# A change to a kernel

A Trainium2 kernel in raw Bass. Each change is traced through the code before it is run; then its result is given, and at the end why.

## The inputs

From the reference program:

~~~python
D_MODEL = 1024
BATCH = 1
SEQ = 512
DEPTH = 1
HEAD_DIM = 64
ATT_WIDTH = D_MODEL // 2
RWKV_WIDTH = D_MODEL - ATT_WIDTH
ATT_HEADS = ATT_WIDTH // HEAD_DIM
RWKV_HEADS = RWKV_WIDTH // HEAD_DIM
MIX_WIDTH = ATT_WIDTH + RWKV_WIDTH
DILATED_PATTERNS = ((128, 1), (512, 4), (2048, 16))
DECAY_LORA = 64
AAA_LORA = 64
GATE_LORA = 128
SHIFT_WIDTH = 3 * RWKV_WIDTH + DECAY_LORA + AAA_LORA + GATE_LORA
IN_WIDTH = 3 * ATT_WIDTH + SHIFT_WIDTH
PEER_N_KEYS = 128
PEER_N_EXPERTS = PEER_N_KEYS * PEER_N_KEYS
PEER_HEADS = 8
PEER_KEY_DIM = 256
PEER_TOPK = 16
PEER_TOKEN_BLOCK = 128
NORM_EPS = 1e-6
LNX_EPS = 64e-5
MASK_VALUE = -1e30
RET_W = 3 * D_MODEL // 8
RET_HEADS = RET_W // HEAD_DIM
HGRN_W = 3 * D_MODEL // 8
HGRN_HEADS = HGRN_W // HEAD_DIM
HGRN_DK = HEAD_DIM
GLA_W = D_MODEL // 4
GLA_HEADS = GLA_W // HEAD_DIM
GLA_DK = HEAD_DIM // 2
GLA_QK = GLA_HEADS * GLA_DK
GLA_GATE_RANK = 16
GLA_TAU = 16.0
D_MIX = RET_W + HGRN_W + GLA_W
CHUNK = 64
ROPE_BASE = 10000.0
def setup_inputs(seed=0):
    out = dict(first_inputs(seed))
    for name, value in second_inputs(seed + 1).items():
        if name != "x":
            out[name + "_2"] = value
    return out
def setup_inputs(seed=0):
    import zlib
    import numpy as np
    out = dict(_drawn_inputs(seed))
    spreads = {}
    factors = {'norm1_g': 4.017,
     'q_norm_g': 8.0,
     'k_norm_g': 8.0,
     'w_decay_up': 6.894,
     'k_k': 3.93,
     'k_a': 3.237,
     'lnx_g': 8.0,
     'lnx_b': 8.0,
     'norm2_g': 8.0,
     'peer_w_query': 3.061,
     'peer_sub_keys1': 3.006,
     'peer_sub_keys2': 3.229,
     'peer_u': 3.38,
     'peer_v': 3.004,
     'norm_mix_2': 5.812,
     'norm_ffn_2': 6.405,
     'ret_norm_2': 8.0,
     'hgrn_norm_2': 8.0,
     'gla_ba_2': 8.0,
     'gla_norm_2': 8.0,
     'router_group_b_2': 8.0,
     'router_expert_b_2': 34.868,
     'norm_final_2': 8.861}
    for name, (base, spread) in spreads.items():
        noise = np.random.default_rng([zlib.crc32(name.encode()), seed]).standard_normal(out[name].shape)
        drawn = base * np.exp(spread * noise) if base else spread * noise
        out[name] = jnp.asarray(drawn.astype(out[name].dtype))
    for name, factor in factors.items():
        out[name] = (out[name] * factor).astype(out[name].dtype)
    return out
~~~

## The kernel

This version passes the check below. Parts that the changes do not touch are left out, as marked.

~~~python
from contextlib import ExitStack
import math
import numpy as np
import concourse.bass as bass
from concourse import mybir
ALU = mybir.AluOpType
ACT = mybir.ActivationFunctionType
AX = mybir.AxisListType
F32 = mybir.dt.float32
F32R = mybir.dt.float32r
I32 = mybir.dt.int32
U32 = mybir.dt.uint32
P = 128
S = 512
TT = S // P
D = 1024
KD = D // P
HD = 64
# ... lines 19 to 28 left out
MOE_UNITS = (2 * KD * D_EXPERT + D_EXPERT // P * D) // MOE_UNIT
# ... lines 30 to 45 left out
RC = 64
RLEVELS = [2, 4, 8, 16, 32]
MIX_LEVELS = [1, 2, 4, 8, 16, 32]
def constant_tables():
# ... lines 50 to 70 left out
    masked = np.where(count > 0, dist, 1e30)
# ... lines 72 to 100 left out
class Core:
# ... lines 102 to 105 left out
        self.bank = [ctx.enter_context(nc.psum_tensor(f"bank{i}", [P, S], F32)) for i in range(8)]
# ... lines 107 to 110 left out
    def sems(self, ctx, *names):
        held = ExitStack()
        found = []
        for name in names:
            n = self.names[name] = self.names.get(name, 0) + 1
            found.append(held.enter_context(self.nc.semaphore(name if n == 1 else f"{name}_{n}")))
        ctx.callback(self.retire, found, held)
        return found if len(found) > 1 else found[0]
# ... lines 119 to 152 left out
        self.core, self.items, self.issued = core, items, 0
# ... lines 154 to 171 left out
def tiled(ap, n):
    return ap.unsqueeze(1).to_broadcast([ap.shape[0], n, ap.shape[1]])
def allocate(core):
    nc = core.nc
    core.x = core.sb("x", [P, KD, S])
    core.vec = core.sb("vec", [P, NVEC])
    core.ident = core.sb("ident", [P, P])
    core.ones = core.sb("ones", [P, P])
    core.headones = core.sb("headones", [P, P])
    core.cond = core.sb("cond", [P, 2 * KD])
    core.mod = core.sb("mod", [P, 12 * KD])
    core.gain = core.sb("gain", [P, 4 * KD])
    core.root = core.sb("root", [P, S])
    core.h_rows = nc.dram_tensor("h_rows_kept", (S, D), F32, kind="Internal").ap()
    core.answered = nc.dram_tensor("answered", (2 * S, D), F32, kind="Internal").ap()
def stage_load(core, m):
    nc = core.nc
    with ExitStack() as st:
        in_loaded = core.sems(st, "in_loaded")
# ... lines 191 to 203 left out
class Modulation:
    SLOTS, SUMS, BANK = 3, 3, 5
    ITEMS, NEEDED = 24, 4
    def __init__(self, core, st):
        self.core, self.issued = core, 0
        self.w = core.sb("mod_w", [P, self.SLOTS, KD, S], ctx=st)
        self.acc = core.sb("mod_acc", [P, self.SUMS, 2, S], ctx=st)
        self.weighed, self.acc_ready, self.summed, self.added = core.sems(st, "mod_weighed", "mod_acc_ready", "mod_summed", "mod_added")
# ... lines 212 to 242 left out
        core = self.core
# ... lines 244 to 255 left out
def stage_norm(core, out, gain, shift):
    nc, x, total = core.nc, core.x, core.bank[0]
    with ExitStack() as st:
        rms = core.sb("rms", [P, S], ctx=st)
        squared, summed, rooted, scaled, shifted = core.sems(
# ... lines 261 to 295 left out
def stage_front(core, first, plan, h, m):
    nc, ring, x = core.nc, core.ring, core.x
    units = [(i, kind) + tile for i, (kind, tiles) in enumerate(tiles_of(core, first, plan)) for tile in tiles]
# ... lines 299 to 302 left out
    with ExitStack() as st:
        rms = core.root
        bank_full, emptied, squared, summed, logged, inverted, scaled, shifted = core.sems(
# ... lines 306 to 375 left out
def stage_project(core, first, plan, rhs, only_dve=False, norm=None, root=None, router=None, ahead=None):
# ... lines 377 to 383 left out
    with ExitStack() as st:
        r_hi, r_lo = [core.sb(n, [P, KD, S], F32R, ctx=st) for n in ("rhs_hi", "rhs_lo")]
        w_hi, w_lo = [core.sb(n, [P, CH, S], F32R, ctx=st) for n in ("w_hi", "w_lo")]
        r_upper, r_split, w_upper, w_split, chunk_used, act_emptied, dve_emptied = core.sems(
            st, "r_upper", "r_split", "w_upper", "w_split", "chunk_used", "act_emptied", "dve_emptied")
        low_summed, high_summed = core.sems(st, "low_rows_summed", "high_rows_summed")
        bank_full, scaled, shifted, squared, summed, logged = core.sems(st, "bank_full", "norm_scaled", "shifted", "squared", "norm_summed", "logged")
# ... lines 391 to 408 left out
        with nc.Block() as block:
# ... lines 410 to 423 left out
            def _(act):
                def upper(i, k):
# ... lines 426 to 430 left out
                    act.activation(w_hi[:, c % CH, 0:w.shape[2]], w[:, k, :], ACT.Copy).then_inc(w_upper, 1)
                def row(k):
# ... lines 433 to 436 left out
                    act.activation(r_hi[:, k, :], rhs[:, k, :], ACT.Copy).then_inc(r_upper, 1)
# ... lines 438 to 470 left out
            def _(dve):
# ... lines 472 to 490 left out
                if root is not None:
                    for to, of in ((4, 5), (6, 7)):
                        dve.wait_ge(squared, of + 1)
                        dve.tensor_tensor(rhs[:, to, :], rhs[:, to, :], rhs[:, of, :], ALU.add).then_inc(high_summed, 1)
# ... lines 495 to 499 left out
            def _(pool):
# ... lines 501 to 503 left out
                if root is not None:
                    pool.wait_ge(squared, 4)
                    for to, of in ((0, 1), (2, 3)):
                        pool.tensor_tensor(rhs[:, to, :], rhs[:, to, :], rhs[:, of, :], ALU.add).then_inc(low_summed, 1)
# ... lines 508 to 557 left out
def stage_attention(core, qk, v, att):
    nc, bank = core.nc, core.bank
# ... lines 560 to 563 left out
    with ExitStack() as st:
# ... lines 565 to 570 left out
        bias_loaded = core.sems(st, *[f"bias_loaded{j}" for j in range(BIASES)])
        scored, biased, topped, raised, turned, copied, mixed, inverse, scaled, out_turned, stored = core.sems(
            st, "scored", "biased", "topped", "raised", "turned", "copied", "att_mixed", "inverse", "scaled", "out_turned", "stored")
        half_rows = lambda h: slice(HD * h, HD * h + HD)
        score_bank = lambda u: bank[u % SCORES]
        turn_bank = lambda u: bank[4 + u % 2]
        with nc.Block() as block:
# ... lines 578 to 588 left out
            def _(pe):
# ... lines 590 to 598 left out
                def turn(u):
                    pe.wait_ge(raised, u + 1)
                    if u >= 2:
                        pe.wait_ge(copied, u - 1)
                    for j in range(TT):
                        mm = pe.transpose(turn_bank(u)[:, j * P:j * P + P], score[:, u % SCORES, j * P:j * P + P], core.ident[:, :])
                    mm.then_inc(turned, 1)
# ... lines 606 to 614 left out
                def turn_out(p):
# ... lines 616 to 637 left out
            def _(dve):
# ... lines 639 to 646 left out
                for u, (h, i) in enumerate(UNITS):
                    dve.wait_ge(scored, u // 2 + 1)
                    dve.wait_ge(bias_loaded[h % BIASES], 16 * (h // BIASES + 1))
                    if u >= SCORES:
                        dve.wait_ge(turned, u - SCORES + 1)
# ... lines 652 to 661 left out
            def _(act):
                def copy_turned(u):
                    act.wait_ge(turned, u + 1)
                    if u >= 2:
                        act.wait_ge(mixed, u - 1)
                    act.activation(probT[:, u % 2, :, :], turn_bank(u)[:, :].rearrange("p (j t) -> p j t", j=TT), ACT.Copy).then_inc(copied, 1)
                def store(p):
                    act.wait_ge(out_turned, p + 1)
                    act.activation(att[:, p, :], bank[7][:, :], ACT.Copy).then_inc(stored, 1)
# ... lines 671 to 708 left out
        core = Core(nc, dram, ctx)
# ... lines 710 to 714 left out
        core.ring = WeightRing(core, cuts(dram["w_in"], IN1) + cuts(dram["w_out"], [512] * 2)
                               + cuts(dram["w_query"], [512] * 4) + [in2[i] for i in IN2_ORDER]
                               + cuts(dram["w_out2"], [512] * 2))
# ... lines 718 to 739 left out
def stage_shifted(core, first, h, zr, qk, m):
    nc, ring = core.nc, core.ring
    N = 14
    with ExitStack() as st:
# ... lines 744 to 747 left out
        stay_ready, gains_ready, bank_full, stayed, left, emptied = core.sems(
            st, "stay_ready", "gains_ready", "bank_full", "stayed", "left", "emptied")
        squared, summed, logged, inverted, normed = core.sems(st, "squared", "summed", "logged", "inverted", "normed")
# ... lines 751 to 754 left out
        with nc.Block() as block:
# ... lines 756 to 781 left out
            def _(act):
# ... lines 783 to 785 left out
                for u in range(N):
# ... lines 787 to 796 left out
                    act.activation(zr[:, u, :], core.bank[u % NB][:, :], ACT.Copy, scale=stay[:, u:u + 1]).then_inc(stayed, 1)
# ... lines 798 to 836 left out
def stage_rwkv_inputs(core, zr, sig, a, kk, sel, restart):
    nc = core.nc
    with ExitStack() as st:
# ... lines 840 to 842 left out
        lora_zeroed, loaded, restart_loaded, squashed, bank_full, emptied, made, squared, kk_full, clamped, logged, inverted = core.sems(
            st, "lora_zeroed", "lora_loaded", "restart_loaded", "squashed", "bank_full", "emptied", "kk_made", "squared", "kk_full", "clamped", "logged",
            "inverted")
        UNITS = [(d, f, which) for d in range(2) for f in range(4) for which in range(2)]
        NB = 4
        with nc.Block() as block:
# ... lines 849 to 861 left out
            def _(act):
                act.activation(low[0:HD, :], zr[0:HD, 12, :], ACT.Tanh).then_inc(squashed, 1)
                act.activation(low[HD:P, :], zr[HD:P, 12, :], ACT.Copy).then_inc(squashed, 1)
# ... lines 865 to 867 left out
                for u, (d, f, which) in enumerate(UNITS):
                    act.wait_ge(bank_full, u + 1)
                    dest, bias = (sig, "w_decay0") if which == 0 else (a, "a_gate0")
# ... lines 871 to 878 left out
            def _(pe):
# ... lines 880 to 885 left out
                for u, (d, f, which) in enumerate(UNITS):
                    if u >= NB:
                        pe.wait_ge(emptied, u - NB + 1)
                    pe.matmul(core.bank[u % NB][:, :], lora[:, which, d * S + f * P:d * S + f * P + P], low[:, :],
# ... lines 890 to 904 left out
def stage_rwkv_scan(core, zr, sig, a, kk, sel, restart, mixed):
    nc, bank = core.nc, core.bank
    R, K, V = 0, 4, 8
    ROUNDS, NC, NL = 8, S // RC, len(RLEVELS)
    PAIRS = ROUNDS // 2
    lam = NEG_LOG_DECAY
    with ExitStack() as st:
        masks = core.sb("rwkv_masks", [P, 2 * (2 + NL), RC], ctx=st)
        picks = core.sb("rwkv_picks", [P, 6, RC], U32, ctx=st)
        eye = core.sb("rwkv_eye", [P, RC], ctx=st)
        total = core.sb("rwkv_total", [P, NC], ctx=st)
        step = core.sb("rwkv_step", [P, 2, NC], ctx=st)
        held = core.sb("rwkv_held", [P, 2, HD], ctx=st)
        work = core.sb("rwkv_work", [P, 21, S], ctx=st)
        lent = core.ring.slots[:, :, :].rearrange("p r (j t) -> p (r j) t", t=S)
        own = [work[:, i, :] for i in range(21)]
# ... lines 921 to 926 stand in the diff
        m_rb, m_rk = [lent[0], own[19]], [lent[1], own[20]]
        e1, e2, inv, invT, ka, xs = lent[2:8]
        tri, inv0, invT0 = lent[8:10], lent[10:12], lent[12:14]
        off = [lent[14:14 + NL], lent[14 + NL:14 + 2 * NL]]
        bonus, rstd, gate = [[of[:, f, :] for f in range(PAIRS)] for of in (a, sig, kk)]
        g_up, gate_in = sig[:, 4, :], sig[:, 5, :]
        centre = core.sb("centre", [P, P], ctx=st)
        cols = core.sb("out_cols", [P, PAIRS, 2], ctx=st)
        (g_loaded, gate_raised, gate_plus, gate_squashed, centre_made, cols_made, y_centred, squared, sq_summed, rooted, inverted, rated, bonus_scaled,
# ... lines 936 to 941 stand in the diff
            "rw_xs_full", "rw_xs_out", "rw_z_full", "rw_z_out", "rw_w_full", "rw_w_out", "rw_end_full", "rw_end_out", "rw_gain_out",
            "rw_u_full", "rw_u_out", "rw_s_full", "rw_state_out", "rw_held_out", "rw_y_full", "rw_y_copied", "rw_y_added")
        rev_of = lambda n: n % 2
        pair_of = lambda n: n // 2
        early_late = lambda n: (1, 0) if rev_of(n) else (0, 1)
        order = lambda n: list(range(NC))[::-1] if rev_of(n) else list(range(NC))
        half_rows = lambda j: slice(HD * j, HD * j + HD)
        units = lambda ap: ap.rearrange("p (u t) -> p u t", t=RC)
        chunk = lambda ap, c, h: ap[half_rows(h), c * RC:c * RC + RC]
        mask_of = lambda n, j: masks[:, rev_of(n) * (2 + NL) + j, :]
        pick_of = lambda n, j: tiled(picks[:, rev_of(n) * 3 + j, :], 2 * TT)
# ... lines 953 to 959 stand in the diff
        C_BANK, S3_BANK = (bank[2], bank[3], bank[1], bank[4]), bank[5]
        SIDE = (("centre", 0), ("centre", 1), ("bonus", 0), ("bonus", 1), ("centre", 2), ("sum", 0), ("sum", 1), ("bonus", 2), ("sum", 2),
# ... lines 962 to 972 left out
        with nc.Block() as block:
            @block.sync
            def _(sp):
                core.clear_used(sp)
                sp.dma_start(masks[:, :, :], core.dram["rw_masks"]).then_inc(tables, 16)
                sp.dma_start(picks[:, :, :], core.dram["rw_picks"]).then_inc(tables, 16)
# ... lines 979 to 982 left out
                sp.wait_ge(end_full, 3 * ROUNDS)
# ... lines 984 to 986 left out
            def _(dve):
                def prelude(n, part):
                    f, d = pair_of(n), rev_of(n)
# ... lines 990 to 995 left out
                    elif part == 1:
# ... lines 997 to 1001 left out
                    elif part == 2:
# ... lines 1003 to 1005 left out
                        dve.tensor_tensor(step[:, n % 2, 0:NC - 1], total[:, 0:NC - 1], total[:, 1:NC], ALU.add).then_inc(summed, 1)
                        dve.tensor_scalar(kappa, a[:, 4 * d + f, :], sel[:, f, 0:1], sel[:, f, 1:2], ALU.mult, ALU.add).then_inc(summed, 1)
                        dve.wait_ge(summed, at + 6)
                        dve.tensor_tensor(kappa, kappa, zr[:, K + f, :], ALU.mult).then_inc(summed, 1)
                    elif part == 3:
                        dve.wait_ge(raised, 4 * n + 1)
                        dve.scalar_tensor_tensor(out=alpha, in0=kk[:, f, :], scalar=-1.0, in1=p_prev, op0=ALU.mult, op1=ALU.mult).then_inc(ops_dve, 1)
                    elif part == 4:
                        dve.wait_ge(ops_pool, 2 * n + 1)
                        dve.wait_ge(raised, 4 * n + 3)
                        dve.tensor_tensor(beta, beta, p_inv, ALU.mult).then_inc(ops_dve, 1)
# ... lines 1017 to 1032 stand in the diff
                    dve.wait_ge(z_full, 2 * NL * n + 2 * l + h + 1)
                    if n < 2 and h == 0:
                        dve.wait_ge(eyes, (5 + l if n else l) + 1)
                    to = columns(off[n % 2][l][:, h * 4 * RC:(h + 1) * 4 * RC], m, early).rearrange("p (i b) w -> p i b w", i=TT)
                    ps = compact(z_bank[h][:, 0:2 * RC], m).rearrange("p (i b) w -> p i b w", i=TT)
                    one = columns(mask_of(n, 2 + l), m, early).unsqueeze(1).to_broadcast([P, TT, RC // (2 * m), m])
                    dve.tensor_tensor(to, ps, one, ALU.mult).then_inc(z_out, 1)
                def chain(n, hs):
# ... lines 1041 to 1056 left out
                    else:
                        dve.wait_ge(u_full, 7 * n + k)
                        dve.tensor_tensor(u_sb[:, mine], U_BANK[:, 0:HD], y0[:, mine], ALU.add).then_inc(u_out, 1)
                        if k < NC - 1:
# ... lines 1061 to 1063 left out
                def gains(n):
                    dve.wait_ge(end_full, 3 * n + 3)
                    dve.wait_ge(raised, 4 * n + 4)
                    part = slice(1, NC) if rev_of(n) else slice(0, NC - 1)
                    dve.tensor_tensor(units(gain)[:, part, :], units(bank[END_BANK[2]][:, :])[:, part, :], repeat(step[:, n % 2, 0:NC - 1], HD),
                                      ALU.mult).then_inc(gain_out, 1)
                def add_y(n):
                    if n >= 0 and rev_of(n):
                        y = mixed[:, 4 + pair_of(n), :]
                        dve.wait_ge(y_full, n + 1)
                        dve.wait_ge(y_copied, n // 2 + 1)
                        dve.tensor_tensor(y, Y_BANK[:, :], y, ALU.add).then_inc(y_added, 1)
# ... lines 1076 to 1101 left out
                for t in (tri[0], inv0[0], invT0[0]):
                    dve.tensor_copy(units(t), tiled(eye[:, :], 2 * TT)).then_inc(gram_out, 1)
                prelude(0, 3)
                prelude(0, 4)
                for t in (tri[1], inv0[1], invT0[1]):
                    dve.tensor_copy(units(t), tiled(eye[:, :], 2 * TT)).then_inc(gram_out, 1)
                dve.wait_ge(gram_out, 6)
                for n in range(ROUNDS):
                    ahead = n + 1 < ROUNDS
# ... lines 1111 to 1132 left out
                for hs in range(14):
                    chain(ROUNDS - 1, hs)
# ... lines 1135 to 1138 left out
                add_y(ROUNDS - 1)
# ... lines 1140 to 1151 left out
            def _(pool):
                def rates(n):
                    d, f = rev_of(n), pair_of(n)
                    if n >= 1:
                        pool.wait_ge(z_full, 2 * NL * (n - 1) + 1)
                    pool.tensor_tensor(beta, a[:, 4 * d + f, :], kk[:, f, :], ALU.mult).then_inc(ops_pool, 1)
                def reads(n):
# ... lines 1159 to 1161 left out
                    pool.tensor_tensor(rho[n % 2], zr[:, R + pair_of(n), :], p_at, ALU.mult).then_inc(ops_pool, 1)
                rates(0)
                reads(0)
                pool.wait_ge(tables, 48)
# ... lines 1166 to 1171 stand in the diff
                def bonus_of(f):
                    pool.wait_ge(bonus_scaled, f + 1)
                    pool.tensor_tensor(bonus[f], bonus[f], zr[:, K + f, :], ALU.mult).then_inc(keyed, 1)
                    pool.wait_ge(keyed, f + 1)
                    pool.tensor_tensor(bonus[f], bonus[f], zr[:, R + f, :], ALU.mult).then_inc(weighed, 1)
# ... lines 1177 to 1182 stand in the diff
                        bonus_of(pair_of(n) - 1)
                bonus_of(PAIRS - 1)
# ... lines 1185 to 1192 left out
            def _(act):
                def decays(n, part):
                    at, prev, sign = (e2, e1, lam) if rev_of(n) else (e1, e2, -lam)
# ... lines 1196 to 1201 left out
                    else:
                        act.activation(p_inv, at, ACT.Exp, scale=-sign).then_inc(raised, 1)
                        act.wait_ge(summed, 7 * n + 5)
                        act.activation(step[:, n % 2, 0:NC - 1], step[:, n % 2, 0:NC - 1], ACT.Exp, scale=-0.5 * lam).then_inc(raised, 1)
                def copy_y(n):
                    if n >= 0 and not rev_of(n):
                        act.wait_ge(y_full, n + 1)
                        act.activation(mixed[:, 4 + pair_of(n), :], Y_BANK[:, :], ACT.Copy).then_inc(y_copied, 1)
# ... lines 1210 to 1219 left out
                    act.activation(rstd[f], ps[:, :], ACT.Sqrt, scale=1.0 / HD, bias=64e-5).then_inc(rooted, 1)
                decays(0, 0)
# ... lines 1222 to 1230 stand in the diff
                        for h in range(2):
                            whole = slice(h * 4 * RC, (h + 1) * 4 * RC)
                            act.wait_ge(w_full, 2 * NL * n + 2 * l + h + 1)
                            if l == 0:
                                act.activation(inv[:, whole], w_bank[h][:, 0:4 * RC], ACT.Copy).then_inc(w_out, 1)
                                act.activation(invT[:, whole], w_bank[h][:, 4 * RC:8 * RC], ACT.Copy).then_inc(w_out, 1)
                            else:
                                if l < NL - 1:
                                    act.activation(columns(inv[:, whole], m, early), compact(w_bank[h][:, 0:2 * RC], m), ACT.Copy).then_inc(w_out, 1)
                                act.activation(columns(invT[:, whole], m, late), compact(w_bank[h][:, 4 * RC:6 * RC], m), ACT.Copy).then_inc(w_out, 1)
                        if l == 1 and rev_of(n):
                            scale_bonus(pair_of(n))
                        if l in (1, 2) and n + 1 < ROUNDS:
# ... lines 1244 to 1248 left out
                    for j, to in enumerate((ahat, y0)):
                        act.wait_ge(end_full, 3 * n + j + 1)
                        act.activation(to, bank[END_BANK[j]][:, :], ACT.Copy).then_inc(end_out, 1)
                act.activation(core.root[:, 0:1], core.ones[:, 0:1], ACT.Sqrt)
                for what, f in SIDE:
                    if what == "centre":
                        square(f)
                    elif what == "sum":
                        take_root(f, side_bank((what, f)))
                    elif what == "bonus":
                        act.wait_ge(b_summed, f + 1)
                        act.activation(bonus[f], side_bank((what, f))[:, :], ACT.Copy).then_inc(b_copied, 1)
                    else:
                        act.wait_ge(g_full, f + 1)
                        act.activation(gate[f], side_bank((what, f))[:, :], ACT.Copy).then_inc(g_copied, 1)
# ... lines 1264 to 1266 left out
            def _(pe):
                def turn(n, j):
                    f = pair_of(n)
                    src = (zr[:, V + f, :], alpha, beta, kappa)[j]
                    if j >= 1:
                        pe.wait_ge(ops_dve, 3 * n + j)
                    if n >= 1:
                        if j == 2:
                            pe.wait_ge(end_out, 2 * n)
                        elif j == 3:
                            pe.wait_ge(gain_out, n)
                    for c in range(NC):
                        for h in range(2):
# ... lines 1280 to 1300 stand in the diff
                        c = q * TT + i
                        for h in range(2):
                            if half is None:
                                mm = pe.matmul(chunk(out, i, h), chunk(lhs, c, h), chunk(rhs, c, h), start=True, stop=True)
                            else:
                                mm = pe.matmul(compact(out[half_rows(h), i * RC // 2:(i + 1) * RC // 2], m), chunk(lhs, c, h),
                                               columns(chunk(rhs, c, h), m, half), start=True, stop=True)
                    return mm
                def z_products(n, l):
# ... lines 1310 to 1316 stand in the diff
                def w_products(n, l):
                    early, late = early_late(n)
                    m = RLEVELS[l]
                    was_t = invT0[n % 2] if l == 0 else invT
                    for q in range(2):
# ... lines 1322 to 1325 left out
                            pe.wait_ge(w_out, W_ALL * n + W_INVT(l - 1, q))
                        if l < NL - 1:
                            part_product(w_bank[q][:, 0:4 * RC], was_t, off[n % 2][l], m, None if l == 0 else early, q)
# ... lines 1329 to 1335 stand in the diff
                    mm.then_inc(end_full, 1)
                    pe.wait_ge(xs_out, n + 1)
                    for c in range(NC):
                        for h in range(2):
                            mm = pe.matmul(chunk(bank[END_BANK[1]], c, h), chunk(invT, c, h), chunk(xs, c, h), start=True, stop=True)
# ... lines 1341 to 1347 stand in the diff
                        return
                    k = (hs + 1) // 2
                    c = order(n)[k]
                    if hs % 2 == 0:
# ... lines 1352 to 1355 left out
                        for h in range(2):
                            mm = pe.matmul(chunk(S_BANK, 0, h), chunk(betaN[n % 2], c, h), chunk(u_sb if k else y0, c, h), start=True, stop=True)
                        mm.then_inc(s_full, 1)
                    else:
                        pe.wait_ge(state_out, 7 * n + k)
                        for h in range(2):
                            mm = pe.matmul(chunk(U_BANK, 0, h), chunk(ahat, c, h), chunk(states, k, h), start=True, stop=True)
                        mm.then_inc(u_full, 1)
                def y_of_chunk(n, k):
                    c = order(n)[k]
# ... lines 1366 to 1372 stand in the diff
                    return mm
                def y_products(n, ks):
                    if n < 0:
# ... lines 1376 to 1381 stand in the diff
                        mm = y_of_chunk(n, k)
                    if NC - 1 in ks:
# ... lines 1384 to 1390 stand in the diff
                        chain(n - 1, 4 + g)
                    xs_products(n)
                    chain(n - 1, 9)
                    for l in range(NL):
# ... lines 1395 to 1397 left out
                        else:
                            y_products(n - 1, range(3 * (l - 2), min(3 * (l - 2) + 3, NC)))
# ... lines 1400 to 1406 left out
                def side(i):
                    what, f = SIDE[i]
                    if what == "centre":
                        if f == 0:
                            pe.wait_ge(centre_made, 1)
                        if f == 2:
                            pe.wait_ge(gain_out, ROUNDS)
# ... lines 1414 to 1423 left out
                    elif what == "bonus":
# ... lines 1425 to 1431 left out
                n, last = ROUNDS - 1, PAIRS - 1
                for hs in range(14):
                    chain(n, hs)
# ... lines 1435 to 1440 stand in the diff
                y_of_chunk(n, NC - 1).then_inc(y_full, 1)
                pe.wait_ge(y_added, PAIRS)
                pe.matmul(C_BANK[last][:, :], centre[:, :], mixed[:, 4 + last, :], start=True, stop=True).then_inc(y_centred, 1)
                sum_squares(last, S3_BANK)
def stage_residual(core, first, src, gate, router=None):
# ... lines 1446 to 1453 left out
class TopKeys:
    LOWEST = -3.0e38
    PARTS = 16
    def __init__(self, core, st, sc, idx, gates, scratch, iota):
        self.sc, self.idx, self.gates, self.iota = sc, idx, gates, iota
        self.step, self.gate, self.near_ready, self.near_raised, self.head_ready = core.sems(
# ... lines 1460 to 1472 left out
    def part_of_head(self, dve, g, part):
# ... lines 1474 to 1510 left out
        elif part == 1:
            first_max(two(self.row), two(self.val))
        elif part == 2:
# ... lines 1514 to 1568 left out
    units = [q0(0), ("turn", 0, 0), ("turn", 0, 1), s0(0), q0(1), s0(1), q3(0), q3(1), s3(0), q3(2), s3(1)]
# ... lines 1570 to 1575 left out
def stage_peer(core, first, mixed):
    nc, bank, x, ring = core.nc, core.bank, core.x, core.ring
# ... lines 1578 to 1585 left out
    units, EARLY = query_units()
# ... lines 1587 to 1597 left out
    earlier = {n: mine[i - 1] if i else None for mine in users for i, n in enumerate(mine)}
    landed = {n: 16 * (i + 1) for mine in users for i, n in enumerate(mine)}
    with ExitStack() as st:
# ... lines 1601 to 1618 left out
        (keys_loaded, iota_loaded, pool_gate, scaled, shifted, slot_free, dotted, gelued, weighed, diagonal, y_copied, y_turned, x_added, bank_full,
         act_emptied, squared, summed, rooted, gelu_loaded) = core.sems(st, *names)
# ... lines 1621 to 1645 left out
        with nc.Block() as block:
# ... lines 1647 to 1669 left out
            def _(dve):
# ... lines 1671 to 1689 left out
                for n in range(N):
                    (t, column), j = divmod(n, HK), n % DEPTH
                    if column == 0 and t >= 1:
                        dve.wait_ge(act_emptied, at_unit[("turn", t, 1)] + 1)
# ... lines 1694 to 1711 left out
            def _(act):
                def copy_block(t):
# ... lines 1714 to 1716 left out
                    for half in range(2):
                        act.activation(y[:, half * S:half * S + S], bank[2 * (t % 2) + half][:, :], ACT.Copy).then_inc(y_copied, 1)
# ... lines 1719 to 1727 left out
                def copy_unit(u):
# ... lines 1729 to 1731 left out
                    act.activation(dest(u), shaped(u), ACT.Copy).then_inc(act_emptied, 1)
# ... lines 1733 to 1780 left out
            def _(pe):
# ... lines 1782 to 1829 left out
                def turn(u):
                    _, i, g = units[u]
                    pe.wait_ge(shifted, KD * (2 if i else 1))
                    for j in range(4):
                        mm = pe.transpose(unit_bank(u)[:, j * P:j * P + P], h2[:, 4 * g + j, i * P:i * P + P], core.ident[:, :])
                    return mm
# ... lines 1836 to 1884 left out
        stage_project(core, first, plan, mixed, norm=(core.gain[:, 16:24], core.mod[:, 48:56]), ahead=ahead)
# ... lines 1886 to 1893 left out
class MixerAhead:
# ... lines 1895 to 1905 left out
    def __init__(self, core, st, zt, zg, mixed):
        self.core, self.zt, self.zg = core, zt, zg
# ... lines 1908 to 1913 left out
        self.turned = [mixed[:, i, :] for i in range(6)]
        self.keys = zg[:, 3:6, :]
        (self.angles_loaded, self.wa_loaded, self.rot_loaded, self.restart_loaded, self.step_sem, self.lb_shift, self.lb_raised, self.sig_done, self.floored,
         self.u_full, self.u_biased, self.u_abs, self.u_logged, self.q_raised, self.reduced, self.turned_angle, self.logged, self.low_logged,
         self.sine_done, self.cosine_done, self.rot_full, self.rot_added) = core.sems(
# ... lines 1919 to 1935 left out
        core, zg, keys, logs, low, u = self.core, self.zg, self.keys, self.logs, self.low, self.u
# ... lines 1937 to 1969 left out
    def on_vector(self, dve, c, r_split, emptied_by):
        core, zg, zt, keys, logs, low, u, lb = self.core, self.zg, self.zt, self.keys, self.logs, self.low, self.u, self.lb
# ... lines 1972 to 2033 left out
        if 48 <= c < 51 or 54 <= c < 57:
# ... lines 2035 to 2038 left out
            dve.tensor_tensor(self.turned[i], zt[:, i, :], sin, ALU.mult).then_inc(self.sine_done, 1)
# ... lines 2040 to 2052 left out
    def on_tensor(self, pe, c, act_emptied, n_act):
        bank = self.core.bank
# ... lines 2055 to 2060 left out
        for i in range(6):
            if c == self.ROT_AT[i]:
# ... lines 2063 to 2067 left out
                pe.matmul(bank[self.ROT_BANK[i]][:, :], self.rot[:, :], self.turned[i], start=True, stop=True).then_inc(self.rot_full, 1)
# ... lines 2069 to 2072 left out
def stage_mixer(core, zt, zg, v, mixed, lent, ahead):
    nc, bank = core.nc, core.bank
    NC, NL = S // RC, len(MIX_LEVELS)
    GATED, GLA, RET, UNITS = 3, 3, 4, 7
    with ExitStack() as st:
        picks = core.sb("mix_picks", [P, 1 + NL, RC], U32, ctx=st)
# ... lines 2079 to 2095 left out
        (loaded, v_first, v_last, zeroed, gates_raised, summed, upper, lower, dec_raised, ends_raised, q_ready, k_ready, qe_ready, ke_ready,
         scored, merged, ke_turned, ke_copied, kv_full, stated, y_full, y_copied, squared, rms_full, rms_logged, rms_raised, scaled, gated,
         totals_spread, picks_loaded) = core.sems(
# ... lines 2099 to 2112 left out
        half_rows = lambda j: slice(HD * j, HD * j + HD)
        quarter = lambda j: slice(32 * j, 32 * j + 32)
        units = lambda ap: ap.rearrange("p (u t) -> p u t", t=RC)
        chunk = lambda ap, c, r: ap[r, c * RC:c * RC + RC]
        SQUARE_BANKS = [4, 5, 0, 1, 2, 4, 5, 0]
        Y_BANKS = lambda g, n: bank[5] if n else bank[7]
# ... lines 2119 to 2122 left out
        with nc.Block() as block:
            @block.sync
            def _(sp):
# ... lines 2126 to 2133 left out
                sp.dma_start(picks[:, :, :], core.dram["mix_picks"]).then_inc(picks_loaded, 16)
# ... lines 2135 to 2145 left out
            def _(act):
# ... lines 2147 to 2150 left out
                def ends(g):
# ... lines 2152 to 2158 left out
                    act.activation(total[g % 2][:, :, 1:NC], tiled(cum[g % 2][:, 2 * RC - 1:S:RC], HD), ACT.Exp).then_inc(ends_raised, 1)
                def copy_keys(g):
                    for n in pairs(g):
# ... lines 2162 to 2164 left out
                        to = keN[g % 2]
                        act.activation(to[:, n * width:(n + 1) * width], ps[:, 0:width], ACT.Copy).then_inc(ke_copied, 1)
                def copy_rows(g):
                    for n in pairs(g):
                        j = rows_to(g) + n
                        act.wait_ge(y_full, j + 1)
                        act.activation(mixed[:, ROWS[j], :], Y_BANKS(g, n)[:, :], ACT.Copy).then_inc(y_copied, 1)
# ... lines 2172 to 2216 left out
            def _(pool):
# ... lines 2218 to 2255 left out
                for r in range(3):
# ... lines 2257 to 2259 left out
                    pool.tensor_tensor(units(ke[g % 2]), units(zt[:, 3 + r, :]), tiled(key_decay[:, r, :], NC), ALU.mult).then_inc(ke_ready, 1)
            @block.vector
            def _(dve):
# ... lines 2263 to 2290 left out
                def merge(g, j):
                    for n in pairs(g):
                        no = score_no(g, j, n)
                        dve.wait_ge(scored, no + 1)
                        if j == 0:
# ... lines 2296 to 2300 left out
                            dve.copy_predicated(units(score_of(g, n)), tiled(picks[:, 0, :], NC), units(bank[no % 4][:, :])).then_inc(merged, 1)
                        else:
                            m = MIX_LEVELS[j - 1]
                            ps = bank[no % 4][:, 0:S // 2].rearrange("p (u b w) -> p u b w", u=NC, w=m)
                            to = columns(score_of(g, n), m, 1).rearrange("p (u b) w -> p u b w", u=NC)
                            which = columns(picks[:, j, :], m, 1).unsqueeze(1).to_broadcast([P, NC, RC // (2 * m), m])
                            dve.wait_ge(merged, score_no(g, j - 1, n) + 1)
                            dve.copy_predicated(to, which, ps).then_inc(merged, 1)
# ... lines 2309 to 2372 left out
            def _(pe):
                def score_products(g, j):
# ... lines 2375 to 2379 left out
                    for n in pairs(g):
# ... lines 2381 to 2383 left out
                        to = bank[no % 4]
# ... lines 2385 to 2394 left out
                def turn_keys(g):
                    pe.wait_ge(ke_ready, g + 1)
                    for n in pairs(g):
                        to = bank[3 if g >= RET else 4 + n]
# ... lines 2399 to 2409 left out
                def key_values(g):
# ... lines 2411 to 2414 left out
                    for n in pairs(g):
                        for c in range(NC):
                            for h in range(2):
                                r = half_rows(h)
                                if g == GLA:
                                    k = keN[g % 2][r, n * 32 * NC + c * 32:n * 32 * NC + (c + 1) * 32]
                                    to = by_column(bank[6])[quarter(2 * n + h), :, c]
                                else:
                                    k, to = chunk(keN[g % 2], c, r), by_column(bank[6])[r, :, c]
                                mm = pe.matmul(to, k, chunk(v_of(g, n), c, r), start=True, stop=True)
                    mm.then_inc(kv_full, 1)
                def rows(g):
# ... lines 2427 to 2429 left out
                    for n in pairs(g):
                        j = rows_to(g) + n
                        to = Y_BANKS(g, n)
# ... lines 2433 to 2486 left out
        self.core = core
# ... lines 2488 to 2492 left out
        core = self.core
# ... lines 2494 to 2511 left out
        core = self.core
# ... lines 2513 to 2522 left out
        self.earlier = core.sb("earlier", [P, P], ctx=st)
# ... lines 2524 to 2557 left out
        for to, of in ((0, 1), (2, 3)):
# ... lines 2559 to 2562 left out
        for n, (to, of) in enumerate(((4, 5), (6, 7))):
# ... lines 2564 to 2608 left out
def stage_experts(core, router, out, buf):
    nc, bank, T, N = core.nc, core.bank, MOE_T, MOE_PAIRS
    r = router
    iota, earlier, table = r.iota, r.earlier, r.table
    NF = D_EXPERT // P
    HALF = KD // 2
# ... lines 2615 to 2622 left out
    with ExitStack() as st:
# ... lines 2624 to 2681 left out
        turned = lambda half: turned_bank[half][:, :].rearrange("p (k t) -> p k t", t=P)
# ... lines 2683 to 2687 left out
        with nc.Block() as block:
# ... lines 2689 to 2761 left out
            def _(pe):
# ... lines 2763 to 2794 left out
                def turn(n, half):
                    if half == 0:
                        pe.wait_ge(r.t_arrived[n % MOE_RING], 16 * (n // MOE_RING + 1))
                    if n >= 1:
                        pe.wait_ge(r.tok_copied, 2 * (n - 1) + half + 1)
                    for k in range(HALF):
                        at = (half * HALF + k) * P
                        mm = pe.transpose(turned_bank[half][:, k * P:(k + 1) * P], tokens[:, n % MOE_RING, at:at + P], core.ident[:, :])
                    mm.then_inc(r.tile_turned, 1)
# ... lines 2804 to 2808 left out
                def gate_up(n, k):
                    if k % HALF == 0:
                        pe.wait_ge(r.tok_copied, 2 * n + k // HALF + 1)
                    both = unit_ready(n, k // HALF)
# ... lines 2813 to 2822 left out
                def down(n):
# ... lines 2824 to 2826 left out
                    both = unit_ready(n, MOE_UNITS - 1)
# ... lines 2828 to 3068 left out
~~~

## The check

Each version is built for the chip and then run in the instruction-level simulator with its race detector on. The run must end, and the outputs must be finite and agree with the reference within bounds. A version can fail by a data race, a semaphore race, a deadlock, NaN or inf, wrong values, a read of memory that it has not written, or a refusal by the build. The simulator fills memory that was never written with NaN and refuses most reads of bytes that still belong to an earlier tile. The race detector takes semaphore waits and drains, with what follows from them, as order. Queue order serves between TensorE's matmuls and transposes, except in the row-tile case below; on another engine it does not order a compute instruction's write after an earlier compute instruction's read, whatever the distance. It also counts as data races, when nothing orders them, two engines on one PSUM bank and 32-partition quadrant, reads included; two matmuls from different row tiles of one tiling mode into one bank and quadrant; and two Pool instructions in which different Q7 cores both read or both write the same 16 partitions, the cores being counted from each operand's start partition. A wait on an engine's compute instruction covers its earlier compute instructions. Most reads of SBUF or PSUM bytes last written under another tensor's name are refused, padding included.

## Change 1, to the kernel above

~~~diff
--- before.py
+++ after.py
@@ -921,6 +921,7 @@
         lent = [lent[:, i, :] for i in range(8 * RING)]
         p_at, p_prev, p_inv, alpha, beta, kappa = own[0:6]
         rho = own[6:8]
+        ALPHA_AT, RHO_AT = 3, 6
         alphaN, kappaN = own[8], own[9]
         betaN, vN = own[10:12], own[12:14]
         ahat, y0, u_sb, states, gain = own[14:19]
@@ -936,6 +937,7 @@
          keyed, weighed, b_summed, b_copied, bonused, normed, added, g_full, g_copied) = core.sems(
             st, "g_loaded", "gate_raised", "gate_plus", "gate_squashed", "centre_made", "cols_made", "y_centred", "squared", "sq_summed", "rooted",
             "inverted", "rated", "bonus_scaled", "keyed", "weighed", "b_summed", "b_copied", "bonused", "normed", "added", "g_full", "g_copied")
+        read_out, masked = core.sems(st, "rw_read_out", "rw_masked")
         (tables, eyes, summed, raised, ops_dve, ops_pool, turned, turn_out, grams, gram_out, xs_full, xs_out, z_full, z_out, w_full, w_out,
          end_full, end_out, gain_out, u_full, u_out, s_full, state_out, held_out, y_full, y_copied, y_added) = core.sems(
             st, "rw_tables", "rw_eyes", "rw_summed", "rw_raised", "rw_ops_dve", "rw_ops_pool", "rw_turned", "rw_turn_out", "rw_grams", "rw_gram_out",
@@ -953,7 +955,10 @@
         W_INV = lambda l, h: 4 * l + 2 * h + 1
         W_INVT = lambda l, h: 4 * l + 2 * h + 2 if l < NL - 1 else 4 * l + h + 1
         W_ALL = 4 * (NL - 1) + 2
-        GRAM_EVACS = 6
+        EYES, GRAM_EVACS, READ_EVACS = 6, 7, 4
+        turn_no = lambda n, j: 7 * (n // 2) + (4 + j if rev_of(n) else j + 1)
+        turns_of = lambda n: range(1, 4) if rev_of(n) else range(4)
+        quarter = lambda ap, lo: units(ap)[:, 4 * lo:4 * lo + 4, :]
         TURN_BANK, GRAM_BANK, END_BANK = (2, 3, 0, 1), (7, 2, 3, 0, 1), (7, 0, 1)
         U_BANK, S_BANK, Y_BANK = bank[4], bank[5], bank[6]
         z_bank, w_bank = bank[0:2], bank[2:4]
@@ -1017,16 +1022,18 @@
                         dve.wait_ge(summed, at + 7)
                         dve.tensor_tensor(kappa, kappa, p_inv, ALU.mult).then_inc(ops_dve, 1)
                 def gram(n, g):
-                    out = units(bank[GRAM_BANK[g]][:, :])
                     dve.wait_ge(grams, 5 * n + g + 1)
-                    if g == 0:
-                        dve.copy_predicated(units(tri[n % 2]), pick_of(n, 0), out).then_inc(gram_out, 1)
-                        dve.copy_predicated(units(invT0[n % 2]), pick_of(n, 1), out).then_inc(gram_out, 1)
-                    elif g == 1:
-                        dve.copy_predicated(units(inv0[n % 2]), pick_of(n, 2), out).then_inc(gram_out, 1)
+                    if g == 2:
+                        dve.copy_predicated(units(inv0[n % 2]), pick_of(n, 2), units(bank[GRAM_BANK[g]][:, :])).then_inc(gram_out, 1)
+                        return
+                    lo = g % 3
+                    out = bank[GRAM_BANK[g]][:, :].rearrange("p (c w t) -> p c w t", w=2, t=RC)[:, :, 0, :]
+                    if g < 2:
+                        for to, which in ((tri, 0), (invT0, 1)):
+                            dve.copy_predicated(quarter(to[n % 2], lo), tiled(picks[:, rev_of(n) * 3 + which, :], 4), out).then_inc(gram_out, 1)
                     else:
-                        to = (ka, m_rb[n % 2], m_rk[n % 2])[g - 2]
-                        dve.tensor_tensor(units(to), out, tiled(mask_of(n, 0 if g == 2 else 1), 2 * TT), ALU.mult).then_inc(gram_out, 1)
+                        dve.wait_ge(read_out, READ_EVACS * n + g)
+                        dve.tensor_tensor(quarter(ka, lo), out, tiled(mask_of(n, 0), 4), ALU.mult).then_inc(gram_out, 1)
                 def level(n, l, h):
                     m = RLEVELS[l]
                     early = early_late(n)[0]
@@ -1166,6 +1173,11 @@
                 for d in range(2):
                     for l in range(NL):
                         pool.tensor_copy(units(off[d][l]), tiled(eye[:, :], 2 * TT)).then_inc(eyes, 1)
+                def mask_reads(n):
+                    for i, of in enumerate((m_rb, m_rk)):
+                        pool.wait_ge(read_out, READ_EVACS * n + 2 * i + 2)
+                        pool.tensor_tensor(units(of[n % 2]), units(of[n % 2]), tiled(mask_of(n, 1), 2 * TT), ALU.mult).then_inc(masked, 1)
+                mask_reads(0)
                 def rate_of(f):
                     pool.wait_ge(summed, 7 * (2 * f + 1) + 6)
                     pool.tensor_tensor(bonus[f], a[:, f, :], a[:, f + 4, :], ALU.add).then_inc(rated, 1)
@@ -1177,6 +1189,7 @@
                 for n in range(1, ROUNDS):
                     rates(n)
                     reads(n)
+                    mask_reads(n)
                     if rev_of(n):
                         rate_of(pair_of(n))
                     elif n >= 2:
@@ -1222,9 +1235,16 @@
                 decays(0, 1)
                 for n in range(ROUNDS):
                     early, late = early_late(n)
-                    for j, to in enumerate((vN[n % 2], alphaN, betaN[n % 2], kappaN)):
-                        act.wait_ge(turned, 4 * n + j + 1)
+                    for j in turns_of(n):
+                        to = (vN[pair_of(n) % 2], alphaN, betaN[n % 2], kappaN)[j]
+                        act.wait_ge(turned, turn_no(n, j))
                         act.activation(to, bank[TURN_BANK[j]][:, :], ACT.Copy).then_inc(turn_out, 1)
+                    for g, of in ((0, m_rb), (1, m_rb), (3, m_rk), (4, m_rk)):
+                        act.wait_ge(grams, 5 * n + g + 1)
+                        if g < 2:
+                            act.wait_ge(gram_out, EYES + GRAM_EVACS * n + 2 * g + 2)
+                        of_reads = bank[GRAM_BANK[g]][:, :].rearrange("p (c w t) -> p c w t", w=2, t=RC)[:, :, 1, :]
+                        act.activation(quarter(of[n % 2], g % 3), of_reads, ACT.Copy).then_inc(read_out, 1)
                     act.wait_ge(xs_full, n + 1)
                     act.activation(xs, bank[7][:, :], ACT.Copy).then_inc(xs_out, 1)
                     for l, m in enumerate(RLEVELS):
@@ -1280,21 +1300,30 @@
                             mm = pe.matmul(chunk(bank[TURN_BANK[j]], c, h), chunk(src, c, h), core.ident[half_rows(h), half_rows(h)], start=True, stop=True)
                     mm.then_inc(turned, 1)
                 def gram(n, g):
-                    lhs, rhs = ((beta, alpha), (alpha, beta), (kappa, alpha), (beta, rho[n % 2]), (kappa, rho[n % 2]))[g]
-                    if g == 3:
+                    if g == 0:
                         pe.wait_ge(ops_pool, 2 * n + 2)
-                    if g >= 1:
-                        pe.wait_ge(turn_out, 4 * n + g)
+                    elif g in turns_of(n) or g == 4:
+                        pe.wait_ge(turn_out, turn_no(n, g - 1))
+                    to = bank[GRAM_BANK[g]]
+                    if g == 2:
+                        for c in range(NC):
+                            for h in range(2):
+                                mm = pe.matmul(chunk(to, c, h), chunk(alpha, c, h), chunk(beta, c, h), start=True, stop=True)
+                    else:
+                        both = work[:, ALPHA_AT:RHO_AT + n % 2 + 1:RHO_AT + n % 2 - ALPHA_AT, :]
+                        for i in range(4):
+                            c = 4 * (g % 3) + i
+                            for h in range(2):
+                                mm = pe.matmul(to[half_rows(h), 2 * i * RC:2 * (i + 1) * RC].rearrange("p (w t) -> p w t", w=2), chunk(beta if g < 2 else kappa, c, h),
+                                               both[half_rows(h), :, c * RC:c * RC + RC], start=True, stop=True)
+                    mm.then_inc(grams, 1)
+                def xs_products(n):
+                    pe.wait_ge(turn_out, turn_no(n, 3))
+                    pe.wait_ge(gram_out, EYES + GRAM_EVACS * (n + 1))
+                    pe.wait_ge(read_out, READ_EVACS * n + 1)
                     for c in range(NC):
                         for h in range(2):
-                            mm = pe.matmul(chunk(bank[GRAM_BANK[g]], c, h), chunk(lhs, c, h), chunk(rhs, c, h), start=True, stop=True)
-                    mm.then_inc(grams, 1)
-                def xs_products(n):
-                    pe.wait_ge(turn_out, 4 * n + 4)
-                    pe.wait_ge(gram_out, GRAM_EVACS * (n + 1) + 4)
-                    for c in range(NC):
-                        for h in range(2):
-                            mm = pe.matmul(chunk(bank[7], c, h), chunk(ka, c, h), chunk(vN[n % 2], c, h), start=True, stop=True)
+                            mm = pe.matmul(chunk(bank[7], c, h), chunk(ka, c, h), chunk(vN[pair_of(n) % 2], c, h), start=True, stop=True)
                     mm.then_inc(xs_full, 1)
                 def part_product(out, lhs, rhs, m, half, q):
                     for i in range(TT):
@@ -1310,7 +1339,8 @@
                     early = early_late(n)[0]
                     for q in range(2):
                         if l == 0:
-                            pe.wait_ge(gram_out, GRAM_EVACS * (n + 1) + 5 + q)
+                            pe.wait_ge(gram_out, EYES + GRAM_EVACS * n + 6 + q)
+                            pe.wait_ge(read_out, READ_EVACS * n + 3 + q)
                         else:
                             pe.wait_ge(w_out, W_ALL * n + W_INV(l - 1, q))
                         part_product(z_bank[q], tri[n % 2], inv0[n % 2] if l == 0 else inv, RLEVELS[l], early, q).then_inc(z_full, 1)
@@ -1329,7 +1359,7 @@
                         part_product(w_bank[q][:, 4 * RC:8 * RC], off[n % 2][l], was_t, m, None if l == 0 else late, q).then_inc(w_full, 1)
                 def end_products(n):
                     pe.wait_ge(w_out, W_ALL * (n + 1))
-                    pe.wait_ge(gram_out, GRAM_EVACS * (n + 1) + 6)
+                    pe.wait_ge(gram_out, EYES + GRAM_EVACS * (n + 1))
                     for c in range(NC):
                         for h in range(2):
                             mm = pe.matmul(chunk(bank[END_BANK[0]], c, h), chunk(alphaN, c, h), chunk(invT, c, h), start=True, stop=True)
@@ -1341,7 +1371,7 @@
                     mm.then_inc(end_full, 1)
                     for c in range(NC):
                         for h in range(2):
-                            mm = pe.matmul(chunk(bank[END_BANK[2]], c, h), chunk(kappaN, c, h), chunk(vN[n % 2], c, h), start=True, stop=True)
+                            mm = pe.matmul(chunk(bank[END_BANK[2]], c, h), chunk(kappaN, c, h), chunk(vN[pair_of(n) % 2], c, h), start=True, stop=True)
                     mm.then_inc(end_full, 1)
                 def chain(n, hs):
                     if n < 0:
@@ -1366,7 +1396,7 @@
                     for h in range(2):
                         pe.matmul(chunk(Y_BANK, c, h), chunk(u_sb if k else y0, c, h), chunk(m_rb[n % 2], c, h), start=True, stop=False)
                     for h in range(2):
-                        mm = pe.matmul(chunk(Y_BANK, c, h), chunk(vN[n % 2], c, h), chunk(m_rk[n % 2], c, h), start=False, stop=k == 0)
+                        mm = pe.matmul(chunk(Y_BANK, c, h), chunk(vN[pair_of(n) % 2], c, h), chunk(m_rk[n % 2], c, h), start=False, stop=k == 0)
                     if k >= 1:
                         for h in range(2):
                             mm = pe.matmul(chunk(Y_BANK, c, h), chunk(states, k, h), chunk(rho[n % 2], c, h), start=False, stop=True)
@@ -1376,6 +1406,7 @@
                         return
                     if 0 in ks:
                         pe.wait_ge(u_out, 7 * n + 7)
+                        pe.wait_ge(masked, 2 * (n + 1))
                         if n >= 1:
                             pe.wait_ge(y_added if rev_of(n - 1) else y_copied, (n - 1) // 2 + 1)
                     for k in ks:
@@ -1384,7 +1415,8 @@
                         mm.then_inc(y_full, 1)
                 for n in range(ROUNDS):
                     for j in range(4):
-                        turn(n, j)
+                        if j in turns_of(n):
+                            turn(n, j)
                         chain(n - 1, j)
                     for g in range(5):
                         gram(n, g)
@@ -1435,6 +1467,7 @@
                     if hs % 2 == 0:
                         if hs == 0:
                             pe.wait_ge(y_copied, PAIRS)
+                            pe.wait_ge(masked, 2 * ROUNDS)
                         y_of_chunk(n, hs // 2)
                     side(hs)
                 pe.wait_ge(u_out, 7 * n + 7)
~~~

### Trace

1. The hunks in order.
 - ALPHA_AT=3 and RHO_AT=6 index `work`.
 - New semaphores `read_out` and `masked`.
 - EYES=6, GRAM_EVACS 6→7, READ_EVACS=4; helpers `turn_no`, `turns_of`, `quarter`.
 - DVE `gram`: tri and invT0 in two quarters, inv0 whole, ka in two quarters.
 - Pool: `mask_reads(0)` after the eyes, then `mask_reads(n)` each round, in place on m_rb and m_rk.
 - ACT: copies turns in `turns_of(n)`, then copies the read halves of banks 7, 2, 0, 1.
 - PE: `gram` with a two-part moving operand; new waits in `xs_products`, `z_products`, `end_products`; `vN[pair_of(n) % 2]`; `masked` waits; turn 0 skipped in odd rounds.

2. Operand shape. `both = work[:, ALPHA_AT:RHO_AT + n % 2 + 1:RHO_AT + n % 2 - ALPHA_AT, :]`. For n=0 this is 3:7:3, planes 3 and 6; for n=1 it is 3:8:4, planes 3 and 7. `own[0:6]` puts alpha at 3 and `rho = own[6:8]` matches. The moving operand is [64,2,64], 128 columns, and the output is `to[half, 128i:128i+128]`. Four chunks fill 512 fp32, one bank, within the Trainium skill's PSUM limit of one bank per matmul. Halves h=0 and h=1 write different quadrants, so row tiles do not share a bank and quadrant.

3. Do values land in the right place? g=0,1 use beta with chunks 0-3 and 4-7 (g%3 = 0,1). g=3,4 use kappa with g%3 = 0,1. The reader's view "(c w t)" takes w=0 for alpha products and w=1 for rho products. The pairs beta·alpha, kappa·alpha, beta·rho, kappa·rho and alpha·beta (g=2) match the removed tuple, with picks 0, 1, 2 and masks 0, 1 unchanged. `quarter` gives [P,4,64] against `tiled(...,4)`. Shapes agree.

4. Turn counts. Even round: `turn_no` = 7f+j+1, giving 7f+1..7f+4. Odd: 7f+4+j for j=1..3, giving 7f+5..7f+7. PE issues exactly these and ACT increments `turn_out` likewise. For n=1, g=1 waits `turn_no(1,0)`=4, already met; g=2,3,4 wait 5, 6, 7, the copies out of banks 3, 0, 1. For n=7, g=4 waits 28, the total.

5. Skipping turn 0 leaves bank 2 in odd rounds. Who last used it? `w_bank[0]` of round n-1, read by ACT; `pe.wait_ge(w_out, W_ALL * (n + 1))` in `end_products` of n-1 precedes on PE. The removed turn carried no PE wait for j=0, so nothing is lost with it. The source `zr[:, V + f, :]` has no direction in it, so one vN per pair holds the same data.

6. Is vN overwritten early? vN[f%2] is rewritten in round 2f. Its last earlier reader is y of round 2f-3, issued in round 2f-2. ACT waits `turned` from a later PE instruction, which covers it. `y_products(2f-1)` reads the other slot.

7. gram_out counts. Initial 6, then per round 2+2+1+1+1=7. `xs_products` waits 6+7(n+1): n=0 gives 13, n=3 gives 34, n=7 gives 62, the full total. `z_products` waits 6+7n+6+q, the evacuations of banks 0 and 1, and `read_out` 4n+3+q matches ACT's third and fourth copies.

8. Bank conflicts between DVE and ACT. On banks 7 and 2, ACT waits `EYES + GRAM_EVACS * n + 2 * g + 2`: n=0 gives 8 and 10, after both DVE reads of each bank. On banks 0 and 1 ACT goes first and DVE waits `READ_EVACS * n + g` = 3 and 4, the matching copies. Bank 3 has no read half. Each pair is ordered in one direction.

9. PE overwriting before ACT has read: xs writes bank 7 after read_out 4n+1. z writes bank 0 after 4n+3 and bank 1 after 4n+4. w writes bank 2 after z's wait of 4n+3, which covers ACT's copy 4n+2. Closed for all four.

10. Could that two-way handshake deadlock? ACT g0 needs PE grams and DVE's first two evacuations; DVE g3 needs ACT's third copy, whose own wait is grams 5n+4 and which stands behind ACT's copies for g0 and g1, so it also needs DVE's first four evacuations of the round. PE gram 3 needs `turn_out` for j=2, and all turn copies precede the read copies on ACT. The previous round's PE chain steps need chain results, not these copies. DVE's omitted loop body is not shown; the counts of the passing code imply the order g=0..4. No cycle on the printed lines.

11. Pool. `mask_reads(n)` waits read_out 4n+2 and 4n+4, after both halves of each buffer. Masks are loaded: `pool.wait_ge(tables, 48)` precedes. Operands are SBUF, all starting at partition 0, legal for Pool. Does it delay `rates(n+1)` into a cycle? That already waits for z_full of round n, which itself waits for read_out. `rate_of` now follows mask_reads(n); its printed user region is ACT's `scale_bonus` at l==1, after ACT's copies are done. `bonus_of` waits on the previous round's scaling. No cycle appears.

12. PE reading m_rb and m_rk: `masked` >= 2(n+1), inside y_products with its own n, so y(0) waits 2 and y(6) waits 14. The last round waits 16 at hs==0, before the first y_of_chunk. Pool's total is 16.

13. Rewriting m_rb[n%2] by ACT: it waits grams 5n+1, whose PE instruction follows y(n-2) (issued in round n-1 at l=2,3,4), which itself waited on Pool's masking. So ACT is ordered after both reader and Pool writer. The lent plane is used last in round 6, read before end_products of round 7; `sp.wait_ge(end_full, 3 * ROUNDS)` comes later.

14. Longer life of alpha: its last reader moves from gram 2 to gram 4. The next write, prelude(n+1,3), waits `raised` 4(n+1)+1, posted by ACT decays inside the level loop of round n after a w_full wait. PE has passed gram 4 by then. Rho for the gram: g==0 waits ops_pool 2n+2. Beta and kappa were awaited by turns 2 and 3, kept in every round. Bank 7 at g=0 follows turn 2's `end_out` 2n.

15. The left-out lines 1322-1325 and 1111-1132 may hold further waits; nothing printed contradicts the new counts. Masking after a copy gives the same fp32 product as before.

16. Weighing. No fault was met. The riskiest new access is ACT's read of a bank that DVE also reads; `act.wait_ge(gram_out, EYES + GRAM_EVACS * n + 2 * g + 2)` and `dve.wait_ge(read_out, READ_EVACS * n + g)` close it. The version is expected to pass, with some residue for unseen waits.

Verdict before the run: it passes the check (chance of passing: 88 in 100).

### Result

The version passed the check. It also gave the right result on a Trainium2 chip.

## Why change 1 passed

A near version failed with a data race:

~~~text
PsumBankConflict: PSUM bank conflict (core 0): Activation READ(bank7) and the earlier DVE READ(bank7) both use PSUM bank 7, partitions 0-31, and nothing orders them: the earlier instruction is DVE instruction #378 and engine Activation is only synchronized with DVE instructions through #373.
Prior Instruction I-2377 : DVE CopyPredicated out=[dt.float32@weight_slots_set+6144:[[12288, 128], [1, 256]]] in=[dt.uint32@rwkv_picks_set+64:[[384, 128], [0, 4], [1, 64]], dt.float32@bank7_set:[[512, 128], [128, 4], [1, 64]]]  update:S[rw_gram_out]++1
[cut]
~~~

From that version to this one:

~~~diff
--- before.py
+++ after.py
@@ -1033,4 +1033,5 @@
                             dve.copy_predicated(quarter(to[n % 2], lo), tiled(picks[:, rev_of(n) * 3 + which, :], 4), out).then_inc(gram_out, 1)
                     else:
+                        dve.wait_ge(read_out, READ_EVACS * n + g)
                         dve.tensor_tensor(quarter(ka, lo), out, tiled(mask_of(n, 0), 4), ALU.mult).then_inc(gram_out, 1)
                 def level(n, l, h):
@@ -1241,4 +1242,6 @@
                     for g, of in ((0, m_rb), (1, m_rb), (3, m_rk), (4, m_rk)):
                         act.wait_ge(grams, 5 * n + g + 1)
+                        if g < 2:
+                            act.wait_ge(gram_out, EYES + GRAM_EVACS * n + 2 * g + 2)
                         of_reads = bank[GRAM_BANK[g]][:, :].rearrange("p (c w t) -> p c w t", w=2, t=RC)[:, :, 1, :]
                         act.activation(quarter(of[n % 2], g % 3), of_reads, ACT.Copy).then_inc(read_out, 1)
~~~

The easiest place to break is `gram`'s evacuation. Each of banks 7, 2, 0 and 1 now holds alpha products at w=0, read by DVE, and rho products at w=1, read by Activation. The two reads touch different columns of the same bank and quadrants. The Trainium skill's PSUM page counts reads against reads as a collision, disjoint columns included, and the message applies the same rule.

The near version's message names this pair on bank 7. The DVE CopyPredicated writes `weight_slots` at 6144 = 12 × 512, which is `lent[12]`, `invT0[0]`, with picks at +64, index 1. That makes it the second evacuation of g=0 in an even round. Waiting on `grams` alone orders Activation after PE, not after DVE.

The passing version adds `act.wait_ge(gram_out, EYES + GRAM_EVACS * n + 2 * g + 2)`. In round 0 this is 8 for g=0 and 10 for g=1, each the count after both DVE reads of that bank.

On banks 0 and 1 Activation reads first, and `dve.wait_ge(read_out, READ_EVACS * n + g)` holds DVE to 3 and 4, the matching copies. The message does not name those banks; their conflict without this line is likely.

PE overwrites them only after its `gram_out` and `read_out` waits.

The trace in hindsight. The forecast was right. Step 8 decided it: it found both cross-engine waits and recounted 8, 10, 3 and 4 against the increments. Step 9 closed PE's overwrites, and steps 4 and 7 have the right totals, 28 and 62. Step 10 rested on the left-out order of DVE's `gram` calls, and step 14 on the left-out lines that post `raised` in the level loop. The pass settles both doubts for the simulator, and the separate chip run gave the right result.

To carry over. When a change packs two products into one PSUM bank and lets two engines evacuate them, check for each bank that a semaphore orders the two reads in one direction, even when their columns are disjoint.
